# A change to a kernel

A Trainium2 kernel in raw Bass. Each change is traced through the code before it is run; then its result is given, and at the end why.

## The inputs

From the reference program:

~~~python
D_MODEL = 2048
BATCH = 1
SEQ = 256
DEPTH = 1
DEC_BATCH = 8
DEC_SEQ = 8
PAST_LEN = 2048
PAGE_SIZE = 128
MIX_WIDTH = D_MODEL
POOL_WIDTH = MIX_WIDTH // 2
POOL_WINDOWS = (2, 4, 8, 16)
POOL_GROUPS = len(POOL_WINDOWS)
POOL_GROUP_DIM = POOL_WIDTH // POOL_GROUPS
POOL_CACHE = max(POOL_WINDOWS) - 1
HG_WIDTH = MIX_WIDTH - POOL_WIDTH
HG_HEAD_DIM = 128
HG_HEADS = HG_WIDTH // HG_HEAD_DIM
CHUNK = 16
D_FF = ((8 * D_MODEL // 3 + 255) // 256) * 256
IN_COLS = POOL_WIDTH + 4 * HG_WIDTH
EPS = 1e-6
kernel_name = "hybrid_pool_hgrn2_decode_step"
_drawn_inputs = setup_inputs
def setup_inputs(seed: int = 0) -> dict:
    key = jax.random.key(seed)
    ks = jax.random.split(key, 20)
    nrm = lambda k, s, sc: jax.random.normal(k, s, jnp.float32) * sc
    return {
        "x_prompt": nrm(ks[0], (BATCH, SEQ, D_MODEL), 1.0),
        "x_sample": nrm(ks[1], (DEC_BATCH, DEC_SEQ, D_MODEL), 1.0),
        "cache_pool": nrm(ks[2], (DEPTH, DEC_BATCH, POOL_CACHE, POOL_WIDTH), 1.0),
        "state_hgrn": nrm(ks[3], (DEPTH, DEC_BATCH, HG_HEADS, HG_HEAD_DIM, HG_HEAD_DIM), 0.3),
        "lb_param": nrm(ks[4], (DEPTH + 1, HG_WIDTH), 0.1),
        "norm1": 1.0 + nrm(ks[5], (DEPTH, D_MODEL), 0.02),
        "w_in": nrm(ks[6], (DEPTH, D_MODEL, IN_COLS), D_MODEL ** -0.5),
        "w_pool": nrm(ks[7], (DEPTH, POOL_GROUPS, POOL_GROUP_DIM, POOL_GROUP_DIM), POOL_GROUP_DIM ** -0.5),
        "pool_scale": 1.0 + nrm(ks[8], (DEPTH, POOL_WIDTH), 0.02),
        "hg_norm": 1.0 + nrm(ks[9], (DEPTH, HG_WIDTH), 0.02),
        "w_o": nrm(ks[10], (DEPTH, MIX_WIDTH, D_MODEL), MIX_WIDTH ** -0.5),
        "norm2": 1.0 + nrm(ks[11], (DEPTH, D_MODEL), 0.02),
        "w_gate": nrm(ks[12], (DEPTH, D_MODEL, D_FF), D_MODEL ** -0.5),
        "w_up": nrm(ks[13], (DEPTH, D_MODEL, D_FF), D_MODEL ** -0.5),
        "w_down": nrm(ks[14], (DEPTH, D_FF, D_MODEL), D_FF ** -0.5),
        "norm_f": 1.0 + nrm(ks[15], (D_MODEL,), 0.02),
    }
def setup_inputs(seed=0):
    import zlib
    import numpy as np
    out = dict(_drawn_inputs(seed))
    spreads = {}
    factors = {'pool_scale': 5.481, 'hg_norm': 7.692, 'norm2': 4.665, 'norm_f': 2.739}
    for name, (base, spread) in spreads.items():
        noise = np.random.default_rng([zlib.crc32(name.encode()), seed]).standard_normal(out[name].shape)
        drawn = base * np.exp(spread * noise) if base else spread * noise
        out[name] = __import__('jax').numpy.asarray(drawn.astype(out[name].dtype))
    for name, factor in factors.items():
        out[name] = (out[name] * factor).astype(out[name].dtype)
    return out
~~~

## The kernel

This version passes the check below. Parts that the changes do not touch are left out, as marked.

~~~python
from contextlib import ExitStack
import concourse.bass as bass
from concourse import mybir
F32 = mybir.dt.float32
F32R = mybir.dt.float32r
BF16 = mybir.dt.bfloat16
U32 = mybir.dt.uint32
ALU = mybir.AluOpType
ACT = mybir.ActivationFunctionType
MUL, ADD, SUB = ALU.mult, ALU.add, ALU.subtract
P = 128
D = 2048
KD = D // P
# ... lines 14 to 17 left out
N = TP + NS
# ... lines 19 to 41 left out
U0 = 0
# ... lines 43 to 48 left out
def constant_table(np):
# ... lines 50 to 64 left out
    for g, w in enumerate(WINDOWS):
        c[:, C_IC + 16 * g:C_IC + 16 * g + 16] = 1 / np.minimum(np.arange(16) + 1, w).astype(np.float32)
    return c
def hybrid_kernel(nc, cache_pool, state_hgrn, w_in, w_pool, w_o, w_gate, w_up, w_down,
                  consts, x_turned, w_first_two, w_first_pool, params,
# ... lines 70 to 72 left out
    win_v, wo_v = by_rows(w_in[0]), by_rows(w_o[0])
    wg_v, wu_v, wd_v = by_rows(w_gate[0]), by_rows(w_up[0]), by_rows(w_down[0])
    ctx = ExitStack()
    with ctx:
        def keep(name, shape, dt=F32):
            return ctx.enter_context(nc.sbuf_tensor(name, shape, dt))
        def region(stack, tensors):
            return [stack.enter_context(nc.sbuf_tensor(n, s, d)) for n, s, d in tensors]
        def passing(tensors):
            with ExitStack() as st:
                return region(st, tensors)
        def sem(name):
            return ctx.enter_context(nc.semaphore(name))
        x1 = keep("x_res", [P, KD, N])
        a_hi = keep("a_hi", [P, KD, N], F32R)
        a_lo = keep("a_lo", [P, KD, N], F32R)
        raw = keep("w_raw", [P, 2, KD * P])
        whi = keep("w_hi", [P, 2, KD * P], F32R)
        wlo = keep("w_lo", [P, 2, KD * P], F32R)
        cst = keep("cst", [P, C_END])
        n_par = sum(r for _, r in PARAMS)
        par = keep("par", [P, n_par])
        ones = keep("ones_mat", [P, P])
        pick = keep("pick_cols", [P, 5])
        rbc = keep("rms_bc", [P, N])
        stat = keep("stat", [P, 12])
        lbt = keep("lb_tmp", [P, 6, HEADS])
        oss = keep("o_square_sums", [P, 3])
# ... lines 101 to 106 stand in the diff
        wp, cache_t, st_new = passing([
            ("wp", [P, NG, 2, GC], F32), ("cache_t", [NB * CACHE, PW], F32), ("st", [NS + CACHE, PW], F32)])
        bh_hi = keep("mh_hi", [P, HEADS, N], F32R)
        bh_lo = keep("mh_lo", [P, HEADS, N], F32R)
        xsq, = passing([("xsq", [P, KD, N], F32)])
        zg, sg, zu, hid, sq, acc = passing([(n, [P, N], F32) for n in ("zg", "sg", "zu", "hid", "sq", "acc")])
        with ExitStack() as st:
            region(st, [("pad_ffn", [P, 10 * N], F32)])
            yg, = region(st, [("yg", [P, KD, N], F32)])
        early = ExitStack()
        zf, = region(early, [("zf", [P, N], F32)])
        zq, ga = region(early, [(n, [P, N], F32) for n in ("zq", "ga")])
        tl = region(early, [(f"t{l}", [P, (N if l <= LS else TP) // 2 ** (l + 1), 4], F32) for l in range(LP + 1)])
        qr = region(early, [(f"qr{l}", [P, N if l <= LS else TP], F32) for l in range(LP + 1)])
        kx0, kp = region(early, [("kx0", [P, N], F32), ("kp", [P, TP], F32)])
        km = region(early, [(f"km{l}", [P, CH], F32) for l in range(LP)])
        ks = [kx0[:, TP:N]] + [t[:, :] for t in region(early, [(f"ks{l}", [P, NS], F32) for l in range(1, LS + 1)])]
        UW = CACHE + TP + NB * (CACHE + TS)
        uu, wa, wb, pooled, tails = passing([
            ("uu", [P, 2, 2, UW], F32), ("wa", [P, 2, UW], F32), ("wb", [P, 2, UW], F32), ("pooled", [P, 2, N], F32),
            ("tails", [P, 2, NS + CACHE], F32)])
        with ExitStack() as st:
            region(st, [(n, [P, 2, w], F32) for n, w in (("pad_uu", 2 * UW), ("pad_wa", UW), ("pad_wb", UW), ("pad_pooled", N),
                                                         ("pad_tails", NS + CACHE))])
            po_hi, po_lo, wp_hi, wp_lo = region(st, [(n, [P, 2, w], F32R) for n, w in (
                ("po_hi", N), ("po_lo", N), ("wp_hi", GC), ("wp_lo", GC))])
        late = ExitStack()
        vv, = region(late, [("vv", [P, N], F32)])
        tm, qm = region(late, [("tm", [P, 3, P], F32), ("qm", [P, NB * QSTEP], F32)])
        vt, kt = region(late, [("vt", [P, 3, P], F32), ("kt", [P, 2, P], F32)])
        sc, scs = region(late, [("sc", [P, NC, CH], F32), ("scs", [P, P], F32)])
        s0, sn = region(late, [("s0", [P, NB, P], F32), ("sn", [P, NB, P], F32)])
        k3, v3 = region(late, [("k3", [P, 2, P], F32R), ("v3", [3 * HS, 2, P], F32R)])
        vm, = region(late, [("vm", [P, 2, HB, P], F32R)])
        s1, s2, dg = region(late, [("s1", [P, P], F32), ("s2", [P, P], F32), ("dg", [P, N], F32)])
        late.close()
        early.close()
        bank = [ctx.enter_context(nc.psum_tensor(f"bank{i}", [P, 512], F32)) for i in range(8)]
        zb, (SA, SB, SC, TV, TK, OT) = bank[:2], bank[2:]
        ident = cst[:, C_ID:C_ID + P]
# ... lines 147 to 152 left out
        CHUNKS = ((0, 2), (2, 4), (4, 6), (6, 8), (8, 10), (10, 12), (12, 14), (14, 16))
        BEHIND = (1, 3, 5, 7, 9, 11, 13)
        raw_loaded = [sem("raw_loaded0"), sem("raw_loaded1")]
        hi_ready, lo_ready, piece_used, unit_read = (sem(n) for n in ("hi_ready", "lo_ready", "piece_used", "unit_read"))
# ... lines 157 to 159 left out
        x_loaded = [sem(f"x_loaded{chunk}") for chunk in range(len(CHUNKS))]
        w_first = [sem(f"w_first{chunk}") for chunk in range(len(CHUNKS))]
        w2_loaded = [sem("w2_loaded0"), sem("w2_loaded1")]
        first_hi, first_lo, w3_loaded = (sem(n) for n in ("first_hi", "first_lo", "w3_loaded"))
        fill_done, lb_max, lb_exp, lb_ready = (
            sem(n) for n in ("fill_done", "lb_max", "lb_exp", "lb_ready"))
        dve_link, newton_step = sem("dve_link"), sem("newton_step")
        xsq_act, xsq_dve, first_kept, rms_sum, rms_mean, rms_std, stat_mm = (
            sem(n) for n in ("xsq_act", "xsq_dve", "first_kept", "rms_sum", "rms_mean", "rms_std", "stat_mm"))
# ... lines 169 to 195 left out
        HALF = ((0, 8), (8, 16))
        def first_raw(chunk):
            both = raw[:, :, :].rearrange("p s x -> p (s x)")[:, 2 * CHUNKS[chunk][0] * P:2 * CHUNKS[chunk][1] * P]
            return both.rearrange("p (k u c) -> p k u c", u=2, c=P)
        def side_by_side(w, chunk):
            return w[:, :, CHUNKS[chunk][0] * P:CHUNKS[chunk][1] * P].rearrange("p u (k c) -> p k u c", c=P)
# ... lines 202 to 227 left out
            return bass.AP(ap.tensor, ap.offset + HS * j + 2 ** level,
                           [ap.ap[0], [CH + HS * (CH // HS - 1 - 2 * j), NC], [size, HS // size], [1, 2 ** level]])
        def facing_out(ap, level, j):
            return bass.AP(ap.tensor, ap.offset + HS // 2 * j,
                           [ap.ap[0], [(CH + HS * (CH // HS - 1 - 2 * j)) // 2, NC], [2 ** level, HS // 2 ** (level + 1)],
                            [1, 2 ** level]])
        def right_half(ap, level):
            return ap.rearrange("p (m a j) -> p m a j", a=2, j=2 ** level)[:, :, 1, :]
        def kept(u):
            return xsq[:, 12 + u, :]
        def load_x(eng, chunk):
            k0, k1 = CHUNKS[chunk]
            eng.dma_start(x1[:, k0:k1, :], x_turned[:, k0:k1, :]).then_inc(x_loaded[chunk], 16)
        def store_turned(eng, first):
            for i in range(first, len(Y_PIECES), 2):
                a, b = Y_PIECES[i]
                eng.wait_ge(y_scaled, i + 1)
                eng.dma_start(y_turned[:, a:b, :], yg[:, a:b, :]).then_inc(out_done, 16)
        def first_weights(eng, chunk):
            k0, k1 = CHUNKS[chunk]
            eng.dma_start(raw[:, :, :].rearrange("p s x -> p (s x)").rearrange("p (k c) -> p k c", c=2 * P)[:, k0:k1, :],
                          w_first_two[:, k0:k1, :]).then_inc(w_first[chunk], 16)
        @block.sync
        def _(sp):
            def load(n, par_, view, tiles, col):
                after(sp, lo_ready, 2 * n - 6)
                k0, nk = tiles
                sp.dma_start(raw[:, par_, 0:nk * P].rearrange("p (k c) -> p k c", c=P),
                             view[:, bass.ds(k0, nk), bass.ds(col, P)]).then_inc(raw_loaded[par_], 16)
# ... lines 257 to 270 stand in the diff
            sp.dma_start(cst[:, C_AI:C_END], consts[:, C_AI:C_END]).then_inc(masks_loaded, 16)
            for n in range(U0 + 4, H0):
                sp.wait_ge(lo_ready, 2 * n - 6)
                pool_tile(n, n % 2).then_inc(raw_loaded[n % 2], 16)
                if n == U0 + 4:
                    sp.dma_start(wp[:, :, :, :], w_pool[0].rearrange("g (k p) d -> p g k d", p=P)).then_inc(wp_loaded, 16)
            sp.dma_start(pool_sample[0, :, 0:CACHE - TS, :], cache_pool[0, :, TS:CACHE, :]).then_inc(out_done, 16)
            with sp.Fori(0, HEADS) as h:
                for j, part in enumerate((2, 1, 3, 4)):
                    load(H0 + 4 * h + j, j % 2, win_v, (0, KD), part * PW + h * P)
            with sp.Fori(0, KD // 2) as i:
                for k in range(2):
                    load(O0 + 2 * i + k, k, wo_v, (0, KD), (2 * i + k) * P)
            with sp.Fori(0, BLOCKS) as b:
                with sp.Fori(0, KB) as j:
                    for k, view in enumerate((wg_v, wu_v)):
                        load(F0 + PER_BLOCK * b + 2 * j + k, k, view, (0, KD), (b * KB + j) * P)
                with sp.Fori(0, KD // 2) as j:
                    for k in range(2):
                        load(F0 + 2 * KB + PER_BLOCK * b + 2 * j + k, k, wd_v, (b * KB, KB), (2 * j + k) * P)
            store_turned(sp, 0)
            sp.wait_ge(s2_stored, 16 * HEADS)
            sp.wait_ge(sn_stored, 16 * HEADS)
            sp.wait_ge(out_done, 16 * (3 + len(Y_PIECES)))
        @block.tensor
        def _(pe):
            def unit(n, par_, rhs, halves=HALF, between=(None, None), tile_wait=None,
                     after_tile=None, own_bank=None, read=None):
                after(pe, unit_read, n - 1 if read is None else read)
                last_k = halves[1][1] - 1
                for p, (k0, k1) in enumerate(halves):
                    pe.wait_ge(hi_ready, 2 * n + p - 3)
                    pe.wait_ge(lo_ready, 2 * n + p - 3)
                    for k in range(k0, k1):
                        if tile_wait is not None:
                            tile_wait(k)
                        r_hi, r_lo = rhs(k)
                        cols = slice(k * P, (k + 1) * P)
                        out = (zb[par_] if own_bank is None else own_bank)[:, 0:N]
                        pe.matmul(out, whi[:, par_, cols], r_hi, start=(k == 0), stop=False)
                        pe.matmul(out, whi[:, par_, cols], r_lo, start=False, stop=False)
                        last = pe.matmul(out, wlo[:, par_, cols], r_hi, start=False, stop=(k == last_k))
                        if k == k1 - 1:
                            last.then_inc(piece_used, 1)
                        if after_tile is not None:
                            after_tile(k)
                    if between[p] is not None:
                        between[p]()
            def a_rhs(k):
                return a_hi[:, k, :], a_lo[:, k, :]
            def m_rhs(k):
                if k < HEADS:
                    return bp_hi[:, k, :], bp_lo[:, k, :]
                return bh_hi[:, k - HEADS, :], bh_lo[:, k - HEADS, :]
            def h_rhs(k):
                return h_hi[:, k, :], h_lo[:, k, :]
            def keep_busy(count):
                for _ in range(count):
                    pe.matmul(OT[:, :].rearrange("p (a b) -> p a b", b=P), ones[:, :],
# ... lines 330 to 335 stand in the diff
                cols = slice(k * P, (k + 1) * P)
                for chunk in range(len(CHUNKS)):
                    if k == CHUNKS[chunk][0]:
                        pe.wait_ge(first_hi, chunk + 1)
                        pe.wait_ge(first_lo, chunk + 1)
                for u in range(2):
                    out = zb[u][:, 0:N]
                    pe.matmul(out, whi[:, u, cols], a_hi[:, k, :], start=(k == 0), stop=False)
                    pe.matmul(out, whi[:, u, cols], a_lo[:, k, :], start=False, stop=False)
                    last = pe.matmul(out, wlo[:, u, cols], a_hi[:, k, :], start=False, stop=(k == KD - 1))
                    if u == 0 and k == HALF[0][1] - 1:
# ... lines 347 to 352 stand in the diff
                pe.matmul(TK[:, 0:N], ones[:, :], xsq[:, 0, :], start=True, stop=True).then_inc(rms_sum, 1)
            def cache_tiles(g):
                pe.wait_ge(ident_loaded, 16)
                pe.wait_ge(cache_loaded, 16)
                after(pe, cache_in, g)
                for c in range(2):
                    cols = slice((2 * g + c) * P, (2 * g + c + 1) * P)
                    last = pe.transpose(OT[:, c * P:c * P + NB * CACHE], cache_t[:, cols],
                                        ident[0:NB * CACHE, 0:NB * CACHE])
                last.then_inc(cache_tr, 1)
            def pool_states(g):
                pe.wait_ge(tails_ready, g + 1)
                after(pe, st_copied, g)
                for c in range(2):
                    last = pe.transpose(TK[0:NS + CACHE, c * P:(c + 1) * P], tails[:, c, :], ident)
                last.then_inc(st_tr, 1)
            def pool_product(g):
                pe.wait_ge(po_hi_s, 2 * g + 2)
                pe.wait_ge(po_lo_s, 2 * g + 2)
                for ct, bk in enumerate((SA, SB)):
                    if g >= 1:
                        pe.wait_ge(mp_lo_s, 2 * (g - 1) + ct + 1)
                    cols = slice(ct * P, (ct + 1) * P)
                    for kc in range(2):
                        pe.matmul(bk[:, 0:N], wp_hi[:, kc, cols], po_hi[:, kc, :], start=(kc == 0), stop=False)
                        pe.matmul(bk[:, 0:N], wp_hi[:, kc, cols], po_lo[:, kc, :], start=False, stop=False)
                        last = pe.matmul(bk[:, 0:N], wp_lo[:, kc, cols], po_hi[:, kc, :], start=False, stop=(kc == 1))
                    last.then_inc(pool_mm, 1)
            def spread_rms(k):
                if k == 9:
                    cache_tiles(0)
                    rms_first()
            def fourth_end():
                cache_tiles(2)
                pool_states(0)
            def fifth_end():
                pool_states(1)
            def sixth_mid():
                cache_tiles(3)
# ... lines 392 to 399 stand in the diff
            pe.wait_ge(first_kept, 2)
            unit(U0 + 5, 1, a_rhs, between=(None, fifth_end), read=0)
            unit(U0 + 6, 0, a_rhs, between=(sixth_mid, sixth_end))
            unit(U0 + 7, 1, a_rhs, between=(lambda: pool_product(1), None))
            def rec_scores(r, n):
                pe.wait_ge(kx_ready, (LP + 1) * (r + 1))
                after(pe, k3_lo, r)
                pe.transpose(TK[:, 0:P], kp[:, 0:CH], ident)
                pe.transpose(TK[:, P:TP], kp[:, CH:TP], ident)
                pe.transpose(TK[0:NS, TP:TP + P], ks[LS], ident).then_inc(k_tr, 1)
                pe.wait_ge(mp_lo_s, HEADS)
                pe.wait_ge(q_ready, r + 1)
                pe.wait_ge(qr_ready, (LP + 1) * (r + 1))
                after(pe, s2_ready, r)
                after(pe, sn_ready, r)
                def level(bk, at, l):
                    for j in range(CH // HS):
                        keys_of = km[l][:, HS * j:HS * (j + 1)]
                        rows = bk[HS * j:HS * (j + 1), at:at + P]
                        if l < 5:
                            last = pe.matmul(facing_out(rows, l, j), keys_of, facing(qr[l][:, 0:TP], l, j),
                                             start=True, stop=True)
                        else:
                            c, half = (j % 2, 32) if l == 5 else (j // 2, 64)
                            m = (j // 2 if c == 0 else 1 - j // 2) if l == 5 else 0
                            t0 = c * CH + 2 * half * m + half
                            at_ = c * 64 + half * m
                            last = pe.matmul(rows[:, at_:at_ + half], keys_of, qr[l][:, t0:t0 + half],
                                             start=True, stop=True)
                    return last
                for l in range(4, LP):
                    last = level(SC, (l - 4) * P, l)
# ... lines 432 to 466 left out
            def rec_state(r):
# ... lines 468 to 470 left out
                for c in range(NC):
                    last = pe.matmul(SC[:, c * P:(c + 1) * P], kt[:, c, :], vt[:, c, :], start=True, stop=True)
                last.then_inc(st_mm, 1)
            def rec_out(r):
# ... lines 475 to 484 left out
                for i, bk in enumerate((SA, SB)):
# ... lines 486 to 496 left out
            unit(H0, 0, a_rhs, between=(first_head_mid, None))
            unit(H0 + 1, 1, a_rhs)
            unit(H0 + 2, 0, a_rhs, between=(lambda: pool_product(NG - 1), None))
            def scored_late(n, par_, r):
                unit(n, par_, a_rhs, between=(None, lambda: rec_scores(r, n)))
            def state_and_out(n, par_, r):
                unit(n, par_, a_rhs, between=(lambda: rec_state(r), lambda: rec_out(r)))
            def turned_early(n, par_, r):
                unit(n, par_, a_rhs, between=(lambda: rec_back(r), None))
            scored_late(H0 + 3, 1, 0)
            with pe.Fori(0, HEADS - 1) as i:
                state_and_out(H0 + 4 * i + 4, 0, i)
                unit(H0 + 4 * i + 5, 1, a_rhs)
                turned_early(H0 + 4 * i + 6, 0, i)
                scored_late(H0 + 4 * i + 7, 1, i + 1)
            def part_of(j, k0, k1, used=0):
                for k in range(k0, k1):
                    if k % 8 == 0:
                        pe.wait_ge(hi_ready, 2 * (O0 + j) + k // 8 - 3)
                        pe.wait_ge(lo_ready, 2 * (O0 + j) + k // 8 - 3)
                    r_hi, r_lo = m_rhs(k)
                    cols = slice(k * P, (k + 1) * P)
                    out = zb[j][:, 0:N]
                    pe.matmul(out, whi[:, j, cols], r_hi, start=(k == 0), stop=False)
                    pe.matmul(out, whi[:, j, cols], r_lo, start=False, stop=False)
                    last = pe.matmul(out, wlo[:, j, cols], r_hi, start=False, stop=(k == KD - 1))
                if used:
                    last.then_inc(piece_used, used)
# ... lines 525 to 541 left out
            with pe.Fori(1, KD // 2) as i:
                for k in range(2):
                    unit(O0 + 2 * i + k, k, m_rhs)
# ... lines 545 to 550 left out
            def ffn(b, first, final):
                n0 = F0 + PER_BLOCK * b
                if first:
                    unit(n0, 0, a_rhs, between=(rms_second, None), tile_wait=a2_tile)
                    unit(n0 + 1, 1, a_rhs)
                with pe.Fori(1 if first else 0, KB) as j:
                    unit(n0 + 2 * j, 0, a_rhs)
                    unit(n0 + 2 * j + 1, 1, a_rhs)
# ... lines 559 to 562 left out
                unit(nd, 0, h_rhs, HALF_D, tile_wait=h_tile)
                unit(nd + 1, 1, h_rhs, HALF_D)
                with pe.Fori(1, KD // 2 - 1 if final else KD // 2) as j:
                    for k in range(2):
                        unit(nd + 2 * j + k, k, h_rhs, HALF_D)
                if final:
                    def square_columns(squares, first):
                        for c, t0 in enumerate(Y_TOKENS):
# ... lines 571 to 576 left out
                    unit(nd + KD - 2, 0, h_rhs, HALF_D)
                    unit(nd + KD - 1, 1, h_rhs, HALF_D, between=(None, early_sum))
# ... lines 579 to 583 left out
            with pe.Fori(1, BLOCKS - 1) as b:
                ffn(b, False, False)
            ffn(BLOCKS - 1, False, True)
        @block.scalar
        def _(act):
            def split_hi(n, par_, halves=HALF):
                act.wait_ge(raw_loaded[par_], 8 * (n - par_) - 16)
                for p, tiles in enumerate(halves):
                    hi_piece(n, par_, p, tiles)
            def hi_piece(n, par_, p, tiles):
                k0, k1 = tiles
                after(act, piece_used, 2 * n + p - 3)
                act.activation(whi[:, par_, k0 * P:k1 * P], raw[:, par_, k0 * P:k1 * P], ACT.Copy)\
                   .then_inc(hi_ready, 1)
            act.dma_start(par[:, :], params[:, :]).then_inc(par_loaded, 16)
            act.wait_ge(fill_done, 3)
            act.activation(warm[:, 0:1], epst[:, 0:1], ACT.Sqrt)
            def square(k0):
                act.activation(xsq[:, k0:k0 + 4, :], x1[:, k0:k0 + 4, :], ACT.Square).then_inc(xsq_act, 1)
            def first_piece(chunk):
                act.wait_ge(w_first[chunk], 16)
                act.activation(side_by_side(whi, chunk), first_raw(chunk), ACT.Copy).then_inc(first_hi, 1)
            def cache_copy(g):
                act.wait_ge(cache_tr, g + 1)
                after(act, pooled_ready, g - 1)
                act.wait_ge(pad_zero, 1)
                for c in range(2):
                    seqs = uu[:, g % 2, c, CACHE + TP:UW].rearrange("p (b t) -> p b t", b=NB)[:, :, 0:CACHE]
# ... lines 612 to 617 stand in the diff
                for chunk in range(len(CHUNKS)):
# ... lines 619 to 636 stand in the diff
                act.wait_ge(piece_used, 2 * u + 2)
                act.activation(kept(u), zb[u][:, 0:N], ACT.Copy).then_inc(first_kept, 1)
            split_hi(U0 + 4, 0)
            cache_copy(0)
            act.wait_ge(rms_sum, 1)
            act.activation(xsq[:, 1, :], TK[:, 0:N], ACT.Sqrt, bias=epst[:, 0:1], scale=1.0 / D).then_inc(rms_std, 1)
            act.activation(xsq[:, 2, :], TK[:, 0:N], ACT.Identity, bias=epst[:, 0:1], scale=1.0 / D).then_inc(rms_mean, 1)
            def tail_copy(g):
                act.wait_ge(unit_read, U0 + 2 * g + 2)
                act.wait_ge(cache_in, g + 1)
                after(act, st_tr, g)
                for c in range(2):
                    row = uu[:, g % 2, c, :]
                    act.activation(tails[:, c, 0:NS].rearrange("p (b t) -> p b t", b=NB),
                                   row[:, CACHE + TP:UW].rearrange("p (b t) -> p b t", b=NB)[:, :, CACHE:CACHE + TS],
                                   ACT.Copy)
                    last = act.activation(tails[:, c, NS:], row[:, TP:TP + CACHE], ACT.Copy)
                last.then_inc(tails_ready, 1)
            def state_copy(g):
                act.wait_ge(st_tr, g + 1)
                act.activation(st_new[:, g * TP:(g + 1) * TP], TK[0:NS + CACHE, 0:TP], ACT.Copy).then_inc(st_copied, 1)
            def pool_split(g):
                act.wait_ge(wp_loaded, 16)
                after(act, pool_mm, 2 * g)
                act.activation(wp_hi[:, :, :], wp[:, g, :, :], ACT.Copy).then_inc(po_hi_s, 1)
                act.wait_ge(pooled_ready, g + 1)
                act.activation(po_hi[:, :, :], pooled[:, :, :], ACT.Copy).then_inc(po_hi_s, 1)
            def pool_hi(g):
                for ct, bk in enumerate((SA, SB)):
                    j = 2 * g + ct
                    act.wait_ge(pool_mm, j + 1)
                    act.activation(bp_hi[:, j, :], bk[:, 0:N], ACT.Copy, scale=pcol("pool_scale", j)).then_inc(mp_hi_s, 1)
            cache_copy(1)
            split_hi(U0 + 5, 1)
# ... lines 671 to 676 left out
            split_hi(U0 + 6, 0)
            pool_split(0)
            act.wait_ge(raw_loaded[1], 8 * (U0 + 6) - 16)
            hi_piece(U0 + 7, 1, 0, HALF[0])
            state_copy(1)
            hi_piece(U0 + 7, 1, 1, HALF[1])
# ... lines 683 to 687 left out
            split_hi(U0 + 8, 0)
# ... lines 689 to 705 left out
            def sample_rows(t3, bk, copies):
                for copy in copies:
                    for i in range(2):
                        last = act.activation(t3[copy * HS:(copy + 1) * HS, i, :], bk[i * HS:(i + 1) * HS, TP:TP + P],
                                              ACT.Copy)
                return last
            def rec_tokens(r):
                act.wait_ge(k_tr, r + 1)
                after(act, sn_mm, r)
                act.activation(kt[:, 0:2, :], TK[:, 0:TP].rearrange("p (c v) -> p c v", c=2), ACT.Copy)
                sample_rows(k3, TK, (0, 2)).then_inc(kt_ready, 1)
                act.wait_ge(v_tr, r + 1)
                act.activation(vt[:, 0:2, :], TV[:, 0:TP].rearrange("p (c v) -> p c v", c=2), ACT.Copy)
                act.activation(vt[0:NS, 2, :], TV[0:NS, TP:TP + P], ACT.Copy).then_inc(vt_ready, 1)
# ... lines 720 to 732 left out
            def rec_scale(r):
                act.wait_ge(newton_step, 3 * (r + 2))
                for i in range(3):
                    last = act.activation(tm[:, i, :], OT[:, i * P:(i + 1) * P], ACT.Copy, scale=stat[:, 3 + i:4 + i])
                last.then_inc(o_scaled, 1)
            def decayed(r):
# ... lines 739 to 741 left out
                for b in range(NB):
                    m = TP // TS // 2 + b // 2
                    last = act.activation(sn[:, b, :], s0[:, b, :], ACT.Copy, scale=tl[LS][:, m, 1 + b % 2:2 + b % 2])
# ... lines 745 to 757 left out
            def gate_split(h):
                act.wait_ge(gated, h + 1)
                act.activation(bh_hi[:, h, :], ga[:, :], ACT.Copy).then_inc(gm_hi, 1)
# ... lines 761 to 803 left out
            hi_piece(O0 + 2, 0, 0, HALF[0])
# ... lines 805 to 807 left out
            hi_piece(O0 + 2, 0, 1, HALF[1])
            def h2_part(j):
                act.wait_ge(unit_read, O0 + j + 1)
                act.activation(a_hi[:, j, :], x1[:, j, :], ACT.Copy, scale=pcol("norm2", j)).then_inc(h2_hi, 1)
# ... lines 812 to 820 left out
            def hidden_hi(c, j):
                act.wait_ge(hid_ready, c + 1)
                act.activation(h_hi[:, j, :], hid[:, :], ACT.Copy).then_inc(hid_hi, 1)
            def ffn(b, first, final):
# ... lines 825 to 839 left out
                with act.Fori(1 if first else 0, KB - 1) as j:
                    pair(j, HALF)
                pair(KB - 1, HALF_D)
                nd = n0 + 2 * KB
                def y_part(j):
                    act.wait_ge(unit_read, nd + j + 1)
                    act.activation(yg[:, j, :], x1[:, j, :], ACT.Copy, scale=pcol("norm_f", j)).then_inc(yg_ready, 1)
# ... lines 847 to 877 left out
        def _(dve):
# ... lines 879 to 883 left out
            def split_lo(n, par_, halves=HALF):
                for p, tiles in enumerate(halves):
                    lo_piece(n, par_, p, tiles)
            def lo_piece(n, par_, p, tiles):
                dve.wait_ge(hi_ready, 2 * n + p - 3)
                cols = slice(tiles[0] * P, tiles[1] * P)
                dve.tensor_tensor(wlo[:, par_, cols], raw[:, par_, cols], whi[:, par_, cols].bitcast(F32), SUB)\
                   .then_inc(lo_ready, 1)
            def done(n):
                dve.wait_ge(piece_used, 2 * n + 2)
            def scaled(n, par_, out):
                done(n)
                return dve.tensor_tensor(out, zb[par_][:, 0:N], rbc[:, :], MUL)
            def turned(n, par_):
                done(n)
                z = zb[par_]
                dve.tensor_tensor(vv[:, 0:CH], z[:, 0:CH], rbc[:, 0:CH], MUL)
                dve.tensor_tensor(second_turned(vv), z[:, CH:TP], rbc[:, CH:TP], MUL)
                return dve.tensor_tensor(vv[:, TP:N], z[:, TP:N], rbc[:, TP:N], MUL)
            def split_rest(out_lo, src, out_hi):
                return dve.tensor_tensor(out_lo, src, out_hi.bitcast(F32), SUB)
            dve.memset(ones[:, :], 1.0).then_inc(fill_done, 1)
            dve.memset(pick[:, 0:2], 0.0)
            dve.memset(pick[:, 2:3], 1.0 / D)
            dve.memset(pick[:, 3:5], 0.0)
            dve.memset(oss[:, :], 1.0)
            dve.memset(epst[:, :], EPS).then_inc(fill_done, 1)
            for bk in (SA, SB, SC):
                dve.memset(bk[:, 2 * P:4 * P], 0.0)
            dve.memset(stat[:, :], 0.5).then_inc(fill_done, 1)
            dve.wait_ge(par_loaded, 16)
            def lower_bound_max():
                lb0 = 3 * KD
                rows = par[:, lb0:lb0 + 2 * HEADS].rearrange("p (r h) -> p r h", r=2)
                link(dve.tensor_tensor(lbt[:, 0, :], rows[:, 0, :], rows[:, 1, :], ALU.max))
                dve.tensor_tensor(lbt[:, 1, :], rows[:, 0, :], lbt[:, 0, :], SUB)
                dve.tensor_tensor(lbt[:, 2, :], rows[:, 1, :], lbt[:, 0, :], SUB).then_inc(lb_max, 1)
            def lower_bound():
                dve.wait_ge(lb_exp, 1)
                link(dve.tensor_tensor(lbt[:, 3, :], lbt[:, 1, :], lbt[:, 2, :], ADD))
                link(dve.reciprocal(lbt[:, 0, :], lbt[:, 3, :]))
                link(dve.tensor_tensor(lbt[:, 4, :], lbt[:, 1, :], lbt[:, 0, :], MUL))
                dve.tensor_scalar(lbt[:, 5, :], lbt[:, 4, :], -0.5, 0.5, MUL, ADD)
                dve.tensor_scalar(lbt[:, 3, :], lbt[:, 4, :], 0.5, 0.5, MUL, ADD).then_inc(lb_ready, 1)
            def first_piece(chunk):
# ... lines 929 to 952 stand in the diff
            fold(xsq[:, 0, :], xsq[:, 0, :], xsq[:, 1, :], 5)
            lo_piece(U0 + 4, 0, 0, HALF[0])
            def newton(y, mean, tmp):
                def step(ins):
                    newtons[0] = newtons[0] + 1
                    ins.then_inc(newton_step, 1)
                    dve.wait_ge(newton_step, newtons[0])
                step(dve.scalar_tensor_tensor(out=tmp, in0=y, scalar=-0.5, in1=y, op0=MUL, op1=MUL))
                step(dve.tensor_tensor(tmp, tmp, mean, MUL))
                step(dve.scalar_tensor_tensor(out=y, in0=tmp, scalar=1.5, in1=y, op0=ADD, op1=MUL))
            dve.wait_ge(rms_std, 1)
            link(dve.reciprocal(rbc[:, :], xsq[:, 1, :]))
            dve.wait_ge(rms_mean, 1)
            newtons = [0]
            newton(rbc[:, :], xsq[:, 2, :], xsq[:, 3, :])
            dve.wait_ge(pad_zero, 1)
            def u_part(ft):
                g, c = ft // 2, ft % 2
                if g:
                    done(U0 + ft)
                else:
                    dve.wait_ge(first_kept, ft + 1)
                after(dve, pooled_ready, g - 1)
                after(dve, tails_ready, g - 1)
                row = uu[:, g % 2, c, :]
                z = kept(c) if g == 0 else (SC, TV)[c] if g == 1 else zb[c]
                dve.tensor_tensor(row[:, CACHE:CACHE + TP], z[:, 0:TP], rbc[:, 0:TP], MUL)
                dve.tensor_tensor(row[:, CACHE + TP:UW].rearrange("p (b t) -> p b t", b=NB)[:, :, CACHE:CACHE + TS],
                                  z[:, TP:N].rearrange("p (b t) -> p b t", b=NB),
                                  rbc[:, TP:N].rearrange("p (b t) -> p b t", b=NB), MUL).then_inc(unit_read, 1)
            def pool_means(g):
# ... lines 984 to 991 left out
                for c in range(2):
                    def seqs(ap):
                        return ap[:, c, CACHE + TP:UW].rearrange("p (b t) -> p b t", b=NB)[:, :, CACHE:CACHE + TS]
                    dve.scalar_tensor_tensor(out=pooled[:, c, TP:N].rearrange("p (b t) -> p b t", b=NB),
                                             in0=seqs(win), scalar=inv, in1=seqs(uu[:, g % 2]), op0=MUL, op1=SUB)
                dve.scalar_tensor_tensor(out=pooled[:, :, 16:TP], in0=win[:, :, CACHE + 16:CACHE + TP], scalar=inv,
                                         in1=uu[:, g % 2, :, CACHE + 16:CACHE + TP], op0=MUL, op1=SUB)
                dve.wait_ge(fix_ready, g + 1)
                dve.tensor_tensor(pooled[:, :, 0:16], pooled[:, :, 0:16], uu[:, g % 2, :, CACHE:CACHE + 16], SUB)\
                   .then_inc(pooled_ready, 1)
            def pool_split(g):
                dve.wait_ge(po_hi_s, 2 * g + 1)
                dve.tensor_tensor(wp_lo[:, :, :], wp[:, g, :, :], wp_hi[:, :, :].bitcast(F32), SUB).then_inc(po_lo_s, 1)
                dve.wait_ge(po_hi_s, 2 * g + 2)
                split_rest(po_lo[:, :, :], pooled[:, :, :], po_hi[:, :, :]).then_inc(po_lo_s, 1)
            def pool_lo(g):
                for ct, bk in enumerate((SA, SB)):
                    j = 2 * g + ct
                    dve.wait_ge(mp_hi_s, j + 1)
                    dve.scalar_tensor_tensor(out=bp_lo[:, j, :], in0=bk[:, 0:N], scalar=pcol("pool_scale", j),
                                             in1=bp_hi[:, j, :].bitcast(F32), op0=MUL, op1=SUB).then_inc(mp_lo_s, 1)
            lo_piece(U0 + 4, 0, 1, HALF[1])
            u_part(0)
            u_part(1)
            lo_piece(U0 + 5, 1, 0, HALF[0])
# ... lines 1017 to 1019 left out
            lo_piece(U0 + 5, 1, 1, HALF[1])
            pool_means(0)
            u_part(4)
            split_lo(U0 + 6, 0)
            pool_split(0)
            lo_piece(U0 + 7, 1, 0, HALF[0])
            pool_means(1)
            u_part(5)
            lo_piece(U0 + 7, 1, 1, HALF[1])
# ... lines 1029 to 1032 left out
            split_lo(U0 + 8, 0)
# ... lines 1034 to 1065 left out
            def rec_scores(r):
# ... lines 1067 to 1077 left out
                for l in range(4, LP):
                    put_level(SC, (l - 4) * P, l)
# ... lines 1080 to 1098 left out
            def rec_state(r):
                dve.wait_ge(st_mm, r + 1)
                after(dve, s2_stored, 16 * r)
                dve.tensor_copy(s1[:, :], SC[:, 0:P]).then_inc(s1_ready, 1)
                dve.wait_ge(s1_ready, r + 1)
                dve.scalar_tensor_tensor(out=s2[:, :], in0=s1[:, :], scalar=tl[LP][:, 0, 2:3],
                                         in1=SC[:, P:2 * P], op0=MUL, op1=ADD).then_inc(s2_ready, 1)
            def rec_sample_state(r):
                dve.wait_ge(sn_mm, r + 1)
                dve.wait_ge(sdec_ready, r + 1)
                for i, bk in enumerate((SA, SB)):
# ... lines 1110 to 1132 left out
            def values(n, par_):
                done(n)
                turned(n, par_).then_inc(unit_read, 1)
# ... lines 1136 to 1183 left out
            lo_piece(O0 + 2, 0, 0, HALF[0])
# ... lines 1185 to 1190 left out
            def mixed_lo(j):
                dve.wait_ge(h2_hi, j + 1)
                dve.scalar_tensor_tensor(out=a_lo[:, j, :], in0=x1[:, j, :], scalar=pcol("norm2", j),
                                         in1=a_hi[:, j, :].bitcast(F32), op0=MUL, op1=SUB).then_inc(h2_lo, 1)
            mixed_sum(0, 0)
            lo_piece(O0 + 2, 0, 1, HALF[1])
# ... lines 1197 to 1204 left out
            def ffn(b, first, final):
# ... lines 1206 to 1230 left out
                with dve.Fori(1 if first else 0, KB - 1) as j:
                    pair(j, HALF)
                pair(KB - 1, HALF_D)
                nd = n0 + 2 * KB
                def down(j, par_):
                    done(nd + j)
                    dve.tensor_tensor(x1[:, j, :], x1[:, j, :], zb[par_][:, 0:N], ADD).then_inc(unit_read, 1)
# ... lines 1238 to 1271 left out
        def _(pool):
# ... lines 1273 to 1280 left out
            for g, w in enumerate(WINDOWS):
                pool.wait_ge(unit_read, U0 + 2 * g + 2)
# ... lines 1283 to 1305 left out
            def keys(h):
# ... lines 1307 to 1310 left out
                for part, t0, n in [s[:3] for s in spans] + [(lambda ap: ap[:, TP:N], TP, NS)]:
                    last = pool.tensor_tensor(part(kx0).rearrange("p (m a) -> p m a", a=2),
                                              ones[:, 0:1].unsqueeze(2).to_broadcast([P, n // 2, 2]),
                                              tl[0][:, t0 // 2:(t0 + n) // 2, 1:3], SUB)
# ... lines 1315 to 1336 left out
            pool.wait_ge(fill_done, 3)
# ... lines 1338 to 1341 left out
            for n, part in enumerate((vt[:, 2, :], k3[3 * HS:P, :, :].bitcast(F32), sc[:, :, :], scs[:, :],
# ... lines 1343 to 1374 left out
def kernel(**inputs):
# ... lines 1376 to 1390 left out
    args += [nc.dram_tensor(f"out_{i}", s, F32, kind="ExternalOutput").ap() for i, s in enumerate(OUTS)]
# ... lines 1392 to 1396 left out
~~~

## The check

Each version is built for the chip and then run in the instruction-level simulator with its race detector on. The run must end, and the outputs must be finite and agree with the reference within bounds. A version can fail by a data race, a semaphore race, a deadlock, NaN or inf, wrong values, a read of memory that it has not written, or a refusal by the build. The simulator fills memory that was never written with NaN and refuses most reads of bytes that still belong to an earlier tile.

## Change 1, to the kernel above

~~~diff
--- before.py
+++ after.py
@@ -101,6 +101,8 @@
         epst = keep("eps_col", [P, 1])
         warm = keep("sqrt_warm", [P, 2])
         ystat = keep("y_stat", [P, 4, 3])
+        whi_t, wlo_t, raw_t = passing([("w_hi_third", [P, KD * P], F32R), ("w_lo_third", [P, KD * P], F32R),
+                                       ("w_raw_third", [P, KD * P], F32)])
         h_hi, h_lo = passing([("h_hi", [P, KB, N], F32R), ("h_lo", [P, KB, N], F32R)])
         bp_hi = keep("mp_hi", [P, HEADS, N], F32R)
         bp_lo = keep("mp_lo", [P, HEADS, N], F32R)
@@ -257,14 +259,14 @@
             for chunk in range(len(CHUNKS)):
                 first_weights(sp, chunk)
                 load_x(sp, chunk)
-            def pool_tile(n, par_, tiles=(0, KD)):
-                k0, k1 = tiles
-                return sp.dma_start(raw[:, par_, k0 * P:k1 * P].rearrange("p (k c) -> p k c", c=P),
-                                    w_first_pool[n - 2][:, k0:k1, :])
+                if CHUNKS[chunk][1] % 8 == 0:
+                    p = CHUNKS[chunk][1] // 8 - 1
+                    k0, k1 = HALF[p]
+                    sp.dma_start(raw_t[:, k0 * P:k1 * P].rearrange("p (k c) -> p k c", c=P),
+                                 w_first_pool[0][:, k0:k1, :]).then_inc(w2_loaded[p], 16)
+            def pool_tile(n, par_):
+                return sp.dma_start(raw[:, par_, :].rearrange("p (k c) -> p k c", c=P), w_first_pool[n - 2])
             sp.dma_start(cst[:, C_ID:C_ID + P], consts[:, C_ID:C_ID + P]).then_inc(ident_loaded, 16)
-            sp.wait_ge(first_lo, 4)
-            for p, tiles in enumerate(HALF):
-                pool_tile(2, 0, tiles).then_inc(w2_loaded[p], 16)
             sp.wait_ge(first_lo, len(CHUNKS))
             pool_tile(3, 1).then_inc(w3_loaded, 16)
             sp.dma_start(cache_t[:, :], cache_pool[0].rearrange("b t c -> (b t) c")).then_inc(cache_loaded, 16)
@@ -330,6 +332,15 @@
                               ones[:, :].unsqueeze(1).to_broadcast([P, 4, P]), start=True, stop=True)
             pe.wait_ge(fill_done, 1)
             keep_busy(3)
+            def third_half(p):
+                pe.wait_ge(hi_ready, p + 1)
+                pe.wait_ge(lo_ready, p + 1)
+                for k in range(*HALF[p]):
+                    cols = slice(k * P, (k + 1) * P)
+                    pe.matmul(SC[:, 0:N], whi_t[:, cols], a_hi[:, k, :], start=(k == 0), stop=False)
+                    pe.matmul(SC[:, 0:N], whi_t[:, cols], a_lo[:, k, :], start=False, stop=False)
+                    last = pe.matmul(SC[:, 0:N], wlo_t[:, cols], a_hi[:, k, :], start=False, stop=(k == KD - 1))
+                return last
             for k in range(KD):
                 pe.wait_ge(ahi_ready, k + 1)
                 pe.wait_ge(alo_ready, k + 1)
@@ -347,6 +358,10 @@
                         last.then_inc(piece_used, 1)
                     if k == KD - 1:
                         last.then_inc(piece_used, 1 + u)
+                if k == HALF[0][1] - 1:
+                    pe.wait_ge(fill_done, 3)
+                    third_half(0)
+            third_half(1).then_inc(piece_used, 2)
             def rms_first():
                 pe.wait_ge(fill_done, 3)
                 pe.wait_ge(xsq_dve, 5)
@@ -392,8 +407,6 @@
                 pool_product(0)
             def sixth_end():
                 pool_states(2)
-            pe.wait_ge(fill_done, 3)
-            unit(U0 + 2, 0, a_rhs, own_bank=SC, read=0)
             unit(U0 + 3, 1, a_rhs, between=(None, lambda: cache_tiles(1)), after_tile=spread_rms, own_bank=TV, read=0)
             pe.wait_ge(first_kept, 1)
             unit(U0 + 4, 0, a_rhs, between=(None, fourth_end), read=0)
@@ -612,6 +625,10 @@
                     last = act.activation(seqs, OT[:, c * P:c * P + NB * CACHE].rearrange("p (b t) -> p b t", b=NB),
                                           ACT.Copy)
                 last.then_inc(cache_in, 1)
+            def third_hi(p):
+                act.wait_ge(w2_loaded[p], 16)
+                cols = slice(HALF[p][0] * P, HALF[p][1] * P)
+                act.activation(whi_t[:, cols], raw_t[:, cols], ACT.Copy).then_inc(hi_ready, 1)
             first_piece(0)
             act.wait_ge(par_loaded, 16)
             for k in range(KD):
@@ -619,18 +636,18 @@
                     if k == CHUNKS[chunk][0]:
                         act.wait_ge(x_loaded[chunk], 16)
                 act.activation(a_hi[:, k, :], x1[:, k, :], ACT.Copy, scale=pcol("norm1", k)).then_inc(ahi_ready, 1)
+                if k == HALF[0][1] - 1:
+                    third_hi(0)
                 if k in BEHIND:
                     first_piece(BEHIND.index(k) + 1)
-            square(0)
-            act.wait_ge(w2_loaded[0], 16)
-            hi_piece(2, 0, 0, HALF[0])
+                if k == HALF[0][1] - 1:
+                    square(0)
+            third_hi(1)
             square(4)
-            act.wait_ge(w2_loaded[1], 16)
-            hi_piece(2, 0, 1, HALF[1])
+            act.wait_ge(w3_loaded, 16)
+            hi_piece(3, 1, 0, HALF[0])
             square(8)
             square(12)
-            act.wait_ge(w3_loaded, 16)
-            hi_piece(3, 1, 0, HALF[0])
             hi_piece(3, 1, 1, HALF[1])
             act.wait_ge(xsq_dve, 2)
             for u in range(2):
@@ -929,24 +946,29 @@
                 dve.wait_ge(first_hi, chunk + 1)
                 dve.tensor_tensor(side_by_side(wlo, chunk), first_raw(chunk),
                                   side_by_side(whi, chunk).bitcast(F32), SUB).then_inc(first_lo, 1)
+            def third_lo(p):
+                dve.wait_ge(hi_ready, p + 1)
+                cols = slice(HALF[p][0] * P, HALF[p][1] * P)
+                dve.tensor_tensor(wlo_t[:, cols], raw_t[:, cols], whi_t[:, cols].bitcast(F32), SUB).then_inc(lo_ready, 1)
             first_piece(0)
             for k in range(KD):
                 dve.wait_ge(ahi_ready, k + 1)
                 dve.scalar_tensor_tensor(out=a_lo[:, k, :], in0=x1[:, k, :], scalar=pcol("norm1", k),
                                          in1=a_hi[:, k, :].bitcast(F32), op0=MUL, op1=SUB).then_inc(alo_ready, 1)
+                if k == HALF[0][1] - 1:
+                    third_lo(0)
                 if k in BEHIND:
                     first_piece(BEHIND.index(k) + 1)
-            lo_piece(2, 0, 0, HALF[0])
+            third_lo(1)
             lower_bound_max()
             def fold(out, a, b, count):
                 dve.tensor_tensor(out, a, b, ADD).then_inc(xsq_dve, 1)
                 dve.wait_ge(xsq_dve, count)
             dve.wait_ge(xsq_act, 2)
             fold(xsq[:, 0:4, :], xsq[:, 0:4, :], xsq[:, 4:8, :], 1)
-            lo_piece(2, 0, 1, HALF[1])
+            lo_piece(3, 1, 0, HALF[0])
             dve.wait_ge(xsq_act, 4)
             fold(xsq[:, 8:12, :], xsq[:, 8:12, :], xsq[:, 12:16, :], 2)
-            lo_piece(3, 1, 0, HALF[0])
             fold(xsq[:, 0:4, :], xsq[:, 0:4, :], xsq[:, 8:12, :], 3)
             lo_piece(3, 1, 1, HALF[1])
             fold(xsq[:, 0:2, :], xsq[:, 0:2, :], xsq[:, 2:4, :], 4)
~~~

### Trace

1. The hunks, in order.
 - Allocation: `whi_t`, `wlo_t`, `raw_t`, each KD*P*4 = 8192 bytes per partition, made by `passing`.
 - SP: the tile-2 weights go to `raw_t` in two halves on `w2_loaded[0..1]`, inside the chunk loop. `first_lo >= 4` is removed and `pool_tile` loses its slice.
 - PE: `third_half(p)` writes SC from `whi_t`/`wlo_t`; half 0 follows k=7, half 1 follows k=15, `piece_used` +2. `unit(U0 + 2...)` is removed and its `fill_done` wait moves.
 - ACT: `third_hi`, moved `square` calls, `hi_piece(3,1,0)` earlier.
 - DVE: `third_lo` replaces `lo_piece(2,...)`, and `lo_piece(3,1,0)` moves ahead of fold 2.

2. Do the new tensors share bytes with something live? `passing` frees on return, so `h_hi`, then `bp_hi`, start at the same offset. TP is 256 and NS 64 from the shapes in use (SEQ, and 8x8 samples), so N = 320. Relative bytes: `whi_t` 0-8192, `wlo_t` 8192-16384, `raw_t` 16384-24576. With HEADS = 8, `bp_hi` is 0-10240 and `bp_lo` 10240-20480. `wp` is 4*2*256*4 = 8192 bytes at 20480-28672, and `cache_t` starts at 28672. `bh_hi` covers 20480-30720 and `bh_lo` ends at 40960, so the peak does not grow. `xsq` starts at 40960, clear of the new tensors.

3. Can the `wp` load overwrite the tail of `raw_t` (20480-24576) before it is read? The load is issued in the n = 4 trip, after `sp.wait_ge(lo_ready, 2 * n - 6)`, which is `lo_ready >= 2`. The second increment is `third_lo(1)`, the last reader of `raw_t`. It itself waited `hi_ready >= 2`, so both ACT reads are finished, and both halves had landed by `w2_loaded`. The overlap is ordered, and `wp` does not reach `wlo_t`. The `cache_t` load, which comes sooner, touches bytes beyond 28672.

4. Can `bp_hi`/`bp_lo` writes hit `whi_t`/`wlo_t`/`raw_t` in use? `pool_hi(0)` waits `pool_mm >= 1`, posted by `pool_product(0)` on PE, well after `third_half(1)`. The Trainium skill's TensorE page states that matmuls start and end in program order, so PE's reads are over. PE had waited `lo_ready >= 2`, so DVE's writes are over as well. `pool_lo` waits `mp_hi_s`, which follows that. `h_hi` belongs to the feed-forward stage.

5. Who fills the new names before their first read? `raw_t` half 0 is loaded at chunk 3 (end 8, p = 0), half 1 at chunk 7 (end 16, p = 1). `third_hi(p)` waits `w2_loaded[p]` at 16, one DMA per semaphore. Columns 0-1024 and 1024-2048 match HALF. `third_lo(p)` waits `hi_ready >= p+1`; `third_half(p)` waits both counters. The `w_first_pool[0]` slice is the form the old tile 2 used, and tile 3 uses index 1.

6. Does the removed `first_lo >= 4` expose `raw`? It protected slot 0 against the old tile-2 load, and that load no longer goes there. `pool_tile(3, 1)` still follows `first_lo >= 8`, when all interleaved first pieces are consumed. Slot 0 is next written at n = 4, later on the same SP stream, after that wait.

7. The counters. `hi_ready`: third 1, 2; tile 3 gives 3, 4; tile 4 continues at 5. `lo_ready` counts the same way. Unit 3 waits 2*3+p-3 = 3, 4. SP's n = 5 trip waits `lo_ready >= 4`, tile 3's last read of slot 1. `piece_used`: k=7 gives 1, k=15 gives 2 then 4, `third_half(1)` gives 6, unit 3 gives 8. `first_kept` waits 2 and 4. `hi_piece(3,1,p)` waits 3 and 4, reached only when u=1 has ended, so slot 1 of `whi` is free. `hi_piece(4,0,0)` waits 5, first met at 6; slot 0 was last read by the first pair. `done(2)` waits 6, so `u_part(2)` reads a finished SC. Each counter has a single engine raising it.

8. Is SC disturbed while its sum is open from k=7 to the end? Between come matmuls into `zb[0]` and `zb[1]`, other banks. The Trainium skill's PSUM page limits a `first_mm` clear to its own bank, so SC's bits stay. `start=(k == 0)` occurs only in half 0, `stop` only at k = 15. DVE's memset of SC columns 256-512 precedes the third `fill_done`, and PE waits `fill_done >= 3` before half 0. `rms_first` and `cache_tiles` use TK and OT.

9. Is there a cycle? At k=7 PE waits on `third_lo(0)`, which waits on `third_hi(0)`, which waits on a DMA issued with no wait. ACT's first loop waits only on loads and parameters. After it, `w3_loaded` needs `first_lo >= 8`, DVE's k=13 trip, and `hi_piece(3,1,0)` needs `piece_used >= 3` from PE's k=15, which needs `first_lo` 8 and `alo_ready` 16. DVE reaches those before its `hi_ready >= 3` wait. No link points back.

10. The moved squares and folds. `square(0)` at k=7 reads x1[0:4], loaded under chunks 0 and 1, already awaited. `square(4)` follows, then fold 1 on `xsq_act >= 2`. ACT issues hi 3/0 before squares 8 and 12; DVE does lo 3/0 before waiting `xsq_act >= 4`, the same order. Folds keep counts 1 to 5. `kept` overwrites rows 12 and 13 only after `xsq_dve >= 2`, when fold 2 has read them. Unit 3 needs `lo_ready` 4, issued before fold 4, and fold 5 needs nothing from PE, so `rms_first` is reached.

11. Operand legality: fp32 copies into F32R SBUF tensors by ACT, a bitcast subtraction on DVE, F32R matmuls 320 columns wide into one 512-column bank. All start at partition 0, and no engine touches a memory closed to it.

12. Weighing: the riskiest new access is `raw_t`, whose upper bytes are reloaded as `wp`; the `lo_ready >= 2` wait closes it. Next is the long-open sum in SC, closed by the bank separation and `fill_done >= 3`. No printed line leaves a fault, so a pass is the forecast; left-out Pool lines are the remaining doubt.

Verdict before the run: it passes the check (chance of passing: 88 in 100).

### Result

The version passed the check. It also gave the right result on a Trainium2 chip.

## Why change 1 passed

A near version failed with a data race:

~~~text
RaceCondition: Single-core race (core 0)
WRITE(w_lo_third) without proper synchronization with prior op WRITE(xsq) which is Activation instruction #17, but this WRITE is only synchronized with Activation instructions through #15.
Prior Instruction I-3056 : ACT Activation out=[dt.float32@xsq_set:[[5120, 128], [1, 1280]]] in=[dt.float32@x_res_set:[[5120, 128], [1, 1280]], 0, 1, 0] func=ActivationFunctionType.Square  update:S[xsq_act]++1
[cut]
~~~

From that version to this one:

~~~diff
--- before.py
+++ after.py
@@ -102,5 +102,6 @@
         warm = keep("sqrt_warm", [P, 2])
         ystat = keep("y_stat", [P, 4, 3])
-        raw_t, whi_t = passing([("w_raw_third", [P, KD * P], F32), ("w_hi_third", [P, KD * P], F32R)])
+        whi_t, wlo_t, raw_t = passing([("w_hi_third", [P, KD * P], F32R), ("w_lo_third", [P, KD * P], F32R),
+                                       ("w_raw_third", [P, KD * P], F32)])
         h_hi, h_lo = passing([("h_hi", [P, KB, N], F32R), ("h_lo", [P, KB, N], F32R)])
         bp_hi = keep("mp_hi", [P, HEADS, N], F32R)
@@ -115,5 +116,4 @@
             region(st, [("pad_ffn", [P, 10 * N], F32)])
             yg, = region(st, [("yg", [P, KD, N], F32)])
-        wlo_t, = passing([("w_lo_third", [P, KD * P], F32R)])
         early = ExitStack()
         zf, = region(early, [("zf", [P, N], F32)])
~~~

The place most easily broken is where the three new buffers lie. `passing` frees at once, so a later allocation reuses the bytes. Here `whi_t, wlo_t, raw_t` are allocated just before `h_hi` and `bp_hi`, from the same starting byte: `wlo_t` takes relative bytes 8192 to 16384, while `xsq` begins at 40960, after the kept `bp_hi`, `bp_lo`, `bh_hi` and `bh_lo`. Writes to `xsq` therefore cannot meet `wlo_t`.

The near version differs in allocation alone. Its `wlo_t` came after the `yg` block, where the base is again that of `xsq`, so it covered `xsq` rows 0 to 5 and part of row 6. ACT now runs `third_hi(0)`, a `first_piece`, then `square(0)` at k=7. DVE's `third_lo(0)` waits only `hi_ready` 1, posted by `third_hi(0)`. The message matches: the `w_lo_third` write is ordered through Activation #15, while the Square writing `xsq` is #17. The pair is `third_lo(0)` against `square(0)`: counted from the `par` DMA and the warm-up Sqrt as #1 and #2, `third_hi(0)` is #15 and `square(0)` is #17, and the 1280-element extent is four rows of 320.

The deciding rule comes from the code and the message: where different engines touch bytes that tensors share, the later access needs a wait covering each earlier conflicting access. At the new place, the later `wp` load over the tail of `raw_t` follows `sp.wait_ge(lo_ready, 2 * n - 6)`, 2 at n = 4, which is `third_lo(1)`.

The trace in hindsight. Step 2 decided it, by placing `xsq` at 40960, clear of the new tensors; step 3 closed the one early overlap, `wp` on `raw_t` at 20480 to 24576, with `lo_ready >= 2`. Recounted and right: `piece_used` 1, 2, 4, 6, 8; the hi wait of 3 for tile 3; the eighth `first_lo` at k=13. The trace did not name the `xsq` placement as its riskiest point; the near run shows that it was. Step 4's statement on `h_hi` and the Pool lines rest on left-out code. The pass settles the doubt about those lines for this run of the check, and the chip's right result was reported separately.

To carry over. When a change adds tensors through an allocator that frees and reuses bytes, work out which tensors, earlier and later, share their bytes at that exact place in the allocation order, and check that a wait covers each conflicting access, including ones the same change moved earlier, such as `square(0)`.
